# A change to a kernel

A Trainium2 kernel in raw Bass. Each change is traced through the code before it is run; then its result is given, and at the end why.

## The inputs

From the reference program:

~~~python
D_MODEL = 1024
BATCH = 1
SEQ = 512
DEPTH = 1
DEC_BATCH = 1
DEC_SEQ = 64
PAST_LEN = 256
CHUNK = 64
D_CONV = D_MODEL
CONV_A_WIDTH = 3
N_HEADS = 8
HEAD_K = 128
HEAD_V = 128
KEY_DIM = N_HEADS * HEAD_K
VAL_DIM = N_HEADS * HEAD_V
QKV_DIM = 2 * KEY_DIM + VAL_DIM
CONV_B_WIDTH = 4
D_FF = 4 * D_MODEL
N_ADA = 6
EPS = 1e-6
IN_SPLITS = (D_CONV, D_CONV, D_CONV, KEY_DIM, KEY_DIM, VAL_DIM, VAL_DIM, N_HEADS, N_HEADS, D_MODEL, D_MODEL)
D_IN = sum(IN_SPLITS)
kernel_name = 'hybrid_shortconv_gdn_stream_step'
_drawn_inputs = setup_inputs
def setup_inputs(seed: int = 0) -> dict:
    key = jax.random.key(seed)
    ks = jax.random.split(key, 32)
    nrm = lambda k, shape, s: jax.random.normal(k, shape, jnp.float32) * s
    L = DEPTH
    dt = jnp.exp(jax.random.uniform(ks[20], (L, N_HEADS), jnp.float32, np.log(1e-3), np.log(1e-1)))
    return {
        'x_prompt': nrm(ks[0], (BATCH, SEQ, D_MODEL), 1.0),
        'x_sample': nrm(ks[1], (DEC_BATCH, DEC_SEQ, D_MODEL), 1.0),
        'cache_conv_a': nrm(ks[2], (L, DEC_BATCH, CONV_A_WIDTH - 1, D_CONV), 1.0),
        'cache_conv_qkv': nrm(ks[3], (L, DEC_BATCH, CONV_B_WIDTH - 1, QKV_DIM), 1.0),
        'state_delta': nrm(ks[4], (L, DEC_BATCH, N_HEADS, HEAD_K, HEAD_V), 0.1),
        'c_prompt': nrm(ks[5], (BATCH, D_MODEL), 1.0),
        'c_sample': nrm(ks[6], (DEC_BATCH, D_MODEL), 1.0),
        'ada_w': nrm(ks[7], (L, D_MODEL, N_ADA * D_MODEL), D_MODEL ** -0.5),
        'ada_b': nrm(ks[8], (L, N_ADA * D_MODEL), 0.02),
        'norm1_g': 1.0 + nrm(ks[9], (L, D_MODEL), 0.02),
        'norm2_g': 1.0 + nrm(ks[10], (L, D_MODEL), 0.02),
        'w_in': nrm(ks[11], (L, D_MODEL, D_IN), D_MODEL ** -0.5),
        'conv_a_w': nrm(ks[12], (L, CONV_A_WIDTH, D_CONV), CONV_A_WIDTH ** -0.5),
        'conv_qkv_w': nrm(ks[13], (L, CONV_B_WIDTH, QKV_DIM), CONV_B_WIDTH ** -0.5),
        'a_log': jnp.log(jax.random.uniform(ks[14], (L, N_HEADS), jnp.float32, 1.0, 16.0)),
        'dt_bias': dt + jnp.log(-jnp.expm1(-dt)),
        'out_norm_g': 1.0 + nrm(ks[15], (L, HEAD_V), 0.02),
        'w_a_out': nrm(ks[16], (L, D_CONV, D_MODEL), D_CONV ** -0.5),
        'w_b_out': nrm(ks[17], (L, VAL_DIM, D_MODEL), VAL_DIM ** -0.5),
        'w_o': nrm(ks[18], (L, D_MODEL, D_MODEL), D_MODEL ** -0.5),
        'w_ff1': nrm(ks[19], (L, D_MODEL, D_FF), D_MODEL ** -0.5),
        'w_ff2': nrm(ks[21], (L, D_FF, D_MODEL), D_FF ** -0.5),
        'final_ada_w': nrm(ks[22], (D_MODEL, 2 * D_MODEL), D_MODEL ** -0.5),
        'final_ada_b': nrm(ks[23], (2 * D_MODEL,), 0.02),
        'final_norm_g': 1.0 + nrm(ks[24], (D_MODEL,), 0.02),
    }
def setup_inputs(seed=0):
    import zlib
    import numpy as np
    out = dict(_drawn_inputs(seed))
    spreads = {}
    factors = {'norm2_g': 4.569,
     'out_norm_g': 22.59,
     'final_norm_g': 28.458,
     'final_ada_b': 3.03,
     'cache_conv_a': 5.16}
    for name, (base, spread) in spreads.items():
        noise = np.random.default_rng([zlib.crc32(name.encode()), seed]).standard_normal(out[name].shape)
        drawn = base * np.exp(spread * noise) if base else spread * noise
        out[name] = __import__('jax').numpy.asarray(drawn.astype(out[name].dtype))
    for name, factor in factors.items():
        out[name] = (out[name] * factor).astype(out[name].dtype)
    return out
~~~

## The kernel

This version passes the check below. Parts that the changes do not touch are left out, as marked.

~~~python
import concourse.bass as bass
from concourse import mybir
from concourse.bass import ds
F32 = mybir.dt.float32
F32R = mybir.dt.float32r
ALU = mybir.AluOpType
ACT = mybir.ActivationFunctionType
P = 128
D = 1024
KT = D // P
TP, TS = 512, 64
T = TP + TS
HALF = T // 2
CH = 64
NCH = T // CH
H = 8
HP = H // 2
# ... lines 18 to 21 left out
NQKV = 24
# ... lines 23 to 28 left out
VEC = {}
# ... lines 30 to 34 left out
    VEC[_name] = (_at, _n)
    _at += _n
NVEC = _at
class Chain:
    def __init__(self, eng, sem):
        self.eng, self.sem, self.n, self.base = eng, sem, 0, 0
    def link(self, ins):
        ins.then_inc(self.sem, 1)
        self.n += 1
        self.wait()
    def wait(self):
        self.eng.wait_ge(self.sem, self.base + self.n)
    def note(self, ins):
        ins.then_inc(self.sem, 1)
        self.n += 1
# ... lines 50 to 57 left out
def build(nc, t_in, t_out):
    SB0 = -(-nc.sbuf_base // 32) * 32
    cur = [SB0]
    def sb(name, shape, dt=F32, at=None):
        size = 4
        for s in shape[1:]:
            size *= s
        size = -(-size // 32) * 32
        if at is None:
            at = cur[0]
            cur[0] += size
        return nc.alloc_sbuf_tensor_at(name, shape, dt, offset=at)
    def region(size):
        at = cur[0]
# ... lines 72 to 76 left out
    a_hi = sb("a_hi", [P, KT, T], F32R)
    a_lo = sb("a_lo", [P, KT, T], F32R)
# ... lines 79 to 81 left out
    r_q, r_k, r_v, r_u = region(TILE8), region(TILE8), region(TILE8), region(TILE8)
    qkv = sb("qkv", [P, NQKV, T], at=r_q)
    K, V = qkv[:, 8:16, :], qkv[:, 16:24, :]
    by_chunk = sb("by_chunk", [P, NQKV // 2, NCH, 2, CH], at=r_q)
# ... lines 86 to 95 left out
    ident = sb("ident", [P, P])
    ones = sb("ones", [P, P])
# ... lines 98 to 100 left out
    vecs = sb("vecs", [P, NVEC])
# ... lines 102 to 107 left out
    tokv = sb("tokv", [P, NCH, 12])
    tails = sb("tails", [P, 2, (WB - 1) * NQKV + (WA - 1) * KT])
# ... lines 110 to 112 left out
    xp = sb("xp", [P, 2, 584], at=r_xp)
    r_acc = region(2 * 584 * 4)
    acc = sb("acc", [P, 2, 584], at=r_acc)
    r_ds = cur[0]
    x_tok = sb("x_tok", [P, 5, D], at=r_ds)
    ab_raw = sb("ab_raw", [P, KT, CH], at=r_ds + 20480)
    ab_hi = sb("ab_hi", [P, KT, CH], F32R, at=r_ds + 22528)
    ab_lo = sb("ab_lo", [P, KT, CH], F32R, at=r_ds + 24576)
    vrows = sb("vrows", [P, 3, P], at=r_ds + 26624)
# ... lines 122 to 128 stand in the diff
    mm = sb("mm", [P, 2, 2, HP, CH], at=r_ds + 4096)
    qd = sb("qd", [P, H, CH], at=r_ds + 8192)
    dec = sb("dec", [P, 2, HP, CH], at=r_ds + 10240)
    at_ = sb("at", [P, 2, HP, CH], at=r_ds + 12288)
    kbe = sb("kbe", [P, H, CH], at=r_ds + 12288)
    qkt = sb("qkt", [P, 2, HP, CH], at=r_ds + 14336)
    p1 = sb("p1", [P, 2, HP, CH], at=r_ds + 16384)
    o_sq = sb("o_sq", [P, HP, P], at=r_ds + 16384)
    eg = sb("eg", [P, 2, H, CH], at=r_ds + 18432)
    kdt = sb("kdt", [P, HP, P], at=r_ds + 22528)
    vb = sb("vb", [P, HP, P], at=r_ds + 24576)
    nss, nln, nrm, cq = (sb(f"stat{i}", [P, NCH, HP], at=r_ds + 26624 + 160 * i) for i in range(4))
    st = sb("st", [P, H, P], at=r_ds + 27648)
    AS, FIN0 = 3, 3
    ada_w = sb("ada_w", [P, AS, 2 * D], at=r_ds)
    ada_sum = sb("ada_sum", [P, 2, 2 * D], at=r_ds)
    ada_half = sb("ada_half", [P, AS, D], at=r_ds + 16384)
    fin_vu = sb("fin_vu", [P, 4, 2 * D], at=r_v)
    fin_k = sb("fin_k", [P, 2 * D], at=r_k)
    og = [sb("og_0", [P, T], at=r_rows), sb("og_1", [P, T], at=r_ds + 29184)]
    rstd2 = sb("rstd2", [P, T], at=r_ds + 24576)
    shift = sb("shift", [P, 2, D], at=r_ds)
    final_b = sb("final_b", [P, D], at=r_ds + 8192)
    diag = sb("diag", [P, 2, P], at=r_ds + 12288)
    scaled_x = sb("scaled_x", [P, 2, T], at=r_ds + 13312)
    rstd3 = sb("rstd3", [P, 5], at=r_ds + 20480)
    tail_rows = [sb(f"tail_rows{g}", [P, P], at=r_ds + 29184 + 512 * g) for g in range(2)]
    assert r_ds + 32512 <= nc.sbuf_usable_end, (r_ds + 32512, nc.sbuf_usable_end)
    norm_buf = [xp[:, 0, 0:T], xp[:, 1, 0:T], acc[:, 0, 0:T], acc[:, 1, 0:T]]
    flat = xp[:, :, :].rearrange("p a b -> p (a b)")
# ... lines 159 to 162 left out
    dp = nc.alloc_psum_tensor("dp", [P, 4, 512], F32)
    B0, B1, B2, B3 = (dp[:, i, :] for i in range(4))
    x_spill = nc.dram_tensor("x_spill", [P, KT, T], F32, kind="Internal").ap()
    shift_row = nc.dram_tensor("shift_row", [2, D], F32, kind="Internal").ap()
    gate_e = nc.dram_tensor("gate_e", [1, NCH, H, CH], F32, kind="Internal").ap()
    gate_g = nc.dram_tensor("gate_g", [2, NCH, HP, CH], F32, kind="Internal").ap()
    S = {}
    for group in (
            "rows_in ab_in spilled x_back_in gates_spilled decs_in egs_in s_in s_out caches_out "
            "out_done consts zeros_ready pool_ready",
            "dve_own act_own pool_own",
            "h_free fin_full vecs_t vecs_done xt_ready xt_done ss_all rcol_done diag1_done rb_done ab0_row ada0_t mod_f cexp_done rstd_done t_done hi_split h_ready c_act "
            "ada0_used ada_row_sb ada_t mod_done ada_used ada_added ab_hi_done ab_split ab_ready row_a row_v "
# ... lines 176 to 182 stand in the diff
            "shift_out shift_in shift_done diag_done x_scaled sq_ready3 tot_done rstd3_done z_ready z_free z_done y_half y_act "
            "y_vec y_pool tail_t tail_sb",
    ):
        for name in group.split():
            S[name] = nc.alloc_semaphore(name)
# ... lines 188 to 192 left out
    def span_of(c):
        return slice(c * CH, c * CH + CH)
# ... lines 195 to 197 left out
    def wt(w, col, row=0):
        return w.rearrange("(k p) n -> p k n", p=P)[:, ds(row, KT) if not isinstance(row, int) else slice(row, row + KT),
                                                    ds(col, P)]
    ada_v = A["ada_w"][0].rearrange("(k p) n -> p k n", p=P)
# ... lines 202 to 208 stand in the diff
    block.__enter__()
    @block.sync
    def _(sp):
        for t in range(4):
            sp.dma_start(x_tok[:, t, :], A["x_prompt"][0][t * P:(t + 1) * P, :]).then_inc(x_full[t], 16)
        sp.dma_start(x_tok[0:TS, 4, :], A["x_sample"][0]).then_inc(x_full[4], 16)
# ... lines 215 to 229 left out
        with sp.Fori(1, NQKV // 4) as i:
            for j in range(4):
                load(4 * i + j, i, j, wt(w_in, C_QKV + j * P + i * (4 * P)))
        sp.wait_ge(S["row_a"], 3)
        for e in range(2):
            sp.dma_start(gate_g[e].rearrange("c m i -> m c i"),
                         rows[e:H:2, :].rearrange("p (c i) -> p c i", c=NCH)).then_inc(S["gates_spilled"], 16)
        sp.dma_start(gate_e[0].rearrange("c h i -> h c i"), row_e[0:H, :].rearrange("p (c i) -> p c i", c=NCH))\
            .then_inc(S["gates_spilled"], 16)
        def decays(g):
            c0, n = GROUPS[g]
            if g:
                sp.wait_ge(S["at_done"], g)
# ... lines 243 to 246 left out
        def grown(g):
            c0, n = GROUPS[g]
            sp.wait_ge(S["s_done"], c0 + 1)
# ... lines 250 to 290 left out
        sp.dma_start(t_out["y_s"][0], z_smp[0:TS, :]).then_inc(S["out_done"], 16)
# ... lines 292 to 295 left out
    def _(pool):
        ch = Chain(pool, S["pool_own"])
# ... lines 298 to 306 left out
        ch.link(pool.affine_select(out=ident[:, :], in_=ident[:, :], compare_op=ALU.not_equal, fill=1.0, base=0,
                                   pattern=[[-1, P]], channel_multiplier=1))
# ... lines 309 to 314 left out
        with nc.allow_non_contiguous_dma(reason="16 columns"):
            pool.dma_start(ab_raw[:, :, 0:8], v[:, :, C_AB:C_AB + 8]).then_inc(S["ab_in"], 16)
            pool.dma_start(ab_raw[:, :, 32:40], v[:, :, C_AB + 8:C_AB + 16]).then_inc(S["ab_in"], 16)
            pool.dma_start(bias[0:H, 0:1], A["dt_bias"].rearrange("l h -> h l")).then_inc(S["ab_in"], 16)
            pool.dma_start(bias[0:H, 1:2], A["a_log"].rearrange("l h -> h l")).then_inc(S["ab_in"], 16)
        pool.memset(o_ss[:, 0:1], 0.0).then_inc(S["acc_free"], 2)
        pool.memset(o_ss[:, 1:2], 0.0).then_inc(S["tails_done"], 2)
        pool.memset(o_ss[:, 2:3], 0.0).then_inc(S["o_free"], 1)
# ... lines 323 to 350 left out
        def conv_edge(i, b):
            n = 2 * i + b
            pool.wait_ge(S["acc_free"], n + 1)
            pool.tensor_copy(xp[:, b, 515:518], cache_v[:, n, :]).then_inc(S["pads_done"], 1)
            pool.wait_ge(S["bank_free"], n + 1 + 2)
            pool.tensor_copy(tails_v[:, 0, n, :], xp[:, b, 512:515])
            pool.tensor_copy(tails_v[:, 1, n, :], xp[:, b, 579:582]).then_inc(S["tails_done"], 1)
# ... lines 358 to 375 left out
        def blocks(g, levels):
            n = GROUPS[g][1]
            for l in levels:
                if l == 0:
                    pool.wait_ge(S["at_done"], g + 1)
# ... lines 381 to 387 left out
        pool.wait_ge(S["conv_done"], NQKV)
        pool.wait_ge(S["acc_free"], NQKV + 2)
# ... lines 390 to 396 left out
        pool.wait_ge(S["s_done"], KT + 1)
# ... lines 398 to 402 left out
        pool.wait_ge(S["s_done"], NCH + 1)
        pool.dma_start(t_out["s_s"][0, 0].rearrange("h k v -> k h v"), st[:, :, :]).then_inc(S["s_out"], 16)
        pool.wait_ge(S["o_free"], NCH + 1)
# ... lines 406 to 444 left out
    def _(pe):
        T_ = nc.tensor
        def products(n, b, hi, lo, ready=None, start=0, k0=0, k1=KT, freed=None):
            if k0 == 0:
                pe.wait_ge(S["w_lo_done"], n + 1)
                pe.wait_ge(S["bank_free"], n + 1)
            for k in range(k0, k1):
                if ready:
                    pe.wait_ge(S[ready], start + k + 1)
                for wp, ap in ((w_hi, hi), (w_hi, lo), (w_lo, hi)):
                    for h in range(2):
                        last = T_.matmul(gp[:, 2 * b + h, 0:HALF], wp[:, b, k, :],
                                         ap[:, k, h * HALF:(h + 1) * HALF],
                                         start=(k == 0 and wp is w_hi and ap is hi),
                                         stop=(k == KT - 1 and wp is w_lo))
                if freed and k < KT - 1:
                    last.then_inc(S[freed], 1)
            if k1 == KT:
                last.then_inc(S["tile_done"], 1)
# ... lines 464 to 524 left out
        for t in range(4):
            T_.matmul(gp[:, 2, t * P:(t + 1) * P], ones[:, :], diag1[:, t, :], start=True, stop=True)
        T_.matmul(gp[:, 3, 0:TS], ones[0:TS, :], diag1[0:TS, 4, 0:TS], start=True, stop=True).then_inc(S["rb_done"], 1)
# ... lines 528 to 530 left out
        def ada_columns(bank, src, n):
            pe.wait_ge(S["ada_row_sb"], n)
            for s in range(4):
                last = T_.transpose(bank[:, s * P:(s + 1) * P], src[:, s * P:(s + 1) * P], ident[:, :])
# ... lines 535 to 541 left out
        def gate_rows(k):
            for wp, ap in ((ab_hi, a_hi), (ab_hi, a_lo), (ab_lo, a_hi)):
                for h, bank in enumerate((B1, B2)):
                    last = T_.matmul(bank[0:CH, 0:HALF], wp[:, k, :], ap[:, k, h * HALF:(h + 1) * HALF],
                                     start=(k == 0 and wp is ab_hi and ap is a_hi),
                                     stop=(k == KT - 1 and wp is ab_lo))
            if k == KT - 1:
                last.then_inc(S["ab_ready"], 1)
# ... lines 550 to 567 stand in the diff
            for c in range(NCH):
                for p in range(2):
                    sel = ident[:, :].rearrange("p (q r) -> p q r", q=4)[:, 0:3, p:H:2]
# ... lines 571 to 588 stand in the diff
        def o_turn(c):
            pe.wait_ge(S["o_normed"], c + 1)
            for hp in range(HP):
                last = T_.transpose(B0[:, hp * P:(hp + 1) * P], o_tok[:, hp, :], ident[:, :])
            last.then_inc(S["o_turned"], 1)
        def group_scores(g):
            c0, n = GROUPS[g]
            pe.wait_ge(S["acc_free"], 2 * KT + 2)
            pe.wait_ge(S["s_done"], c0 + 1)
            if c0:
                o_turn(c0 - 1)
            for e in range(n):
                for p, hp, h, b, o in heads:
                    last = T_.matmul((B2, B3)[e][b, hp * P:(hp + 1) * P], Kc[:, hp, c0 + e, p, :],
                                     by_chunk[:, hp:2 * HP:HP, c0 + e, p, :], start=True, stop=True)
            last.then_inc(S["kkqk_ready"], 1)
        def group_heads(g):
            return [(e, 4 * e + hp, p, hp, b, o) for e in range(GROUPS[g][1]) for p, hp, h, b, o in heads]
        def first_inverse(g):
            pe.wait_ge(S["mt_done"], g + 1)
            for e, at, p, hp, b, o in group_heads(g):
                T_.matmul(B2[b, at * CH:(at + 1) * CH], mm[b, 0, e, hp, :], id64[b, :], start=True, stop=True)
                last = T_.matmul(B3[o, at * CH:(at + 1) * CH], id64[b, :], mm[b, 0, e, hp, :], start=True, stop=True)
            last.then_inc(S["m0_ready"], 1)
            if g == 0:
                pe.wait_ge(S["nln_done"], 1)
# ... lines 615 to 617 left out
                last.then_inc(S["nrm_ready"], 1)
# ... lines 619 to 636 left out
        def token_products(g, e):
            c = GROUPS[g][0] + e
            pe.wait_ge(S["acc_free"], NQKV + 2)
            pe.wait_ge(S["m_done"], (g + 1) * NEXP)
            pe.wait_ge(S["s_done"], c + 1)
# ... lines 642 to 644 left out
            pe.wait_ge(S["qd_done"], c + 1)
# ... lines 646 to 653 left out
            pe.wait_ge(S["kbe_done"], c + 1)
            pe.wait_ge(S["o_free"], GROUPS[g][0] + 1)
# ... lines 656 to 669 left out
        def o_product(g, e):
# ... lines 671 to 677 left out
            for p, hp, h, b, o in heads:
                bank = (B2, B3)[p]
# ... lines 680 to 691 left out
        def mixed(g, n0, tiles, steps):
            k = 0
            for at, step, args in steps + ((tiles * KT, None, ()),):
                while k < at:
                    products(n0 + k // KT, k // KT % 2, a_hi, a_lo, k0=k % KT, k1=k % KT + 1)
# ... lines 697 to 701 left out
            mixed(g, N_MIX + 8 * g, 8, tuple((at + late, step, args) for at, step, args in PAIR))
        mixed(KT // 2, N_TAIL, 4, SINGLE)
        o_turn(KT)
        def ada_reduce(r):
            pe.wait_ge(S["ada_row_sb"], 2 * r + 1)
# ... lines 707 to 713 stand in the diff
            if k == 0:
                pe.wait_ge(S["ada_row_sb"], 7)
            if k < FIN0:
                pe.wait_ge(late_full[k], 16 * ((4 * KT - k + AS - 1) // AS + 1))
                w = ada_w[:, k, :]
# ... lines 719 to 721 left out
            for j in range(4):
                last = T_.matmul(B2[32 * j:32 * j + 2, :], c_act[:, k, :], w[:, 512 * j:512 * j + 512],
                                 start=(k == 0), stop=(k == KT - 1))
            last.then_inc(S["ada_used"], 1)
        for n in range(N_TAIL + 4, N_WA):
            products(n, n % 2, a_hi, a_lo, freed="h_free" if n == N_WA - 1 else None)
            if n == N_WA - 3:
                ada_reduce(1)
            elif n == N_WA - 2:
                ada_columns(B3, mrow_l, 4)
        def total(m):
            pe.wait_ge(S["added"], (m + 1) * (KT - 2))
            for b in range(2):
# ... lines 735 to 738 left out
                for h, bank in enumerate((B0, B1)):
# ... lines 740 to 766 left out
        def to_tokens(f):
# ... lines 768 to 772 left out
            T_.transpose(dp[0:TS, 2 + f % 2, 0:P], scaled_x[:, f % 2, TP:T], ident[:, :]).then_inc(S["z_ready"], 1)
# ... lines 774 to 806 left out
        pe.wait_ge(S["tails_done"], 2 + NQKV + KT)
        for g in range(2):
            T_.transpose(dp[0:nt, 2 + g, 0:P], tails[:, g, :], ident[:, :]).then_inc(S["tail_t"], 1)
# ... lines 810 to 827 left out
    def _(act):
        AC = nc.scalar.activation
        ch = Chain(act, S["act_own"])
        def w_split(n, group, j):
            act.wait_ge(raw_full[j], 16 * (group + 1))
            AC(w_hi[:, j % 2, :, :], w_raw[:, j, :, :], ACT.Copy).then_inc(S["w_hi_done"], 1)
        def bank(b):
# ... lines 835 to 862 left out
        ch.link(AC(rstd_col, ms1, ACT.Ln, bias=bias[:, 2:3], scale=1.0 / D))
        AC(rstd_col, rstd_col, ACT.Exp, scale=-0.5).then_inc(S["rcol_done"], 1)
        act.wait_ge(S["vecs_done"], 1)
        a0 = VEC["c_p"][0]
        AC(scales[:, 2].rearrange("p k g -> p (k g)"), vecs[:, a0:a0 + 2 * KT], ACT.Exp, scale=-1.0).then_inc(S["cexp_done"], 1)
# ... lines 868 to 874 left out
        AC(ab_hi[:, :, :], ab_raw[:, :, :], ACT.Copy).then_inc(S["ab_hi_done"], 1)
        w_split(0, 0, 0)
        act.wait_ge(S["rb_done"], 1)
        AC(rstd1[:, :], gp[:, 2:4, :].rearrange("p b c -> p (b c)")[:, 0:T], ACT.Copy).then_inc(S["rstd_done"], 1)
        def ada_rows(bk, dst, n, r):
            act.wait_ge(S["ada_used"], n)
            AC(dst[:, :], bk[:, :], ACT.Copy).then_inc(S["ada_row_sb"], 1)
# ... lines 882 to 887 left out
        def modulated(k, r, b0, f):
# ... lines 889 to 891 left out
            AC(a_hi[:, f, :], t, ACT.Copy).then_inc(S["hi_split"], 1)
# ... lines 893 to 901 left out
        def gates(part):
# ... lines 903 to 908 left out
            elif part == 1:
                ln_exp()
                ch.note(AC(bias[0:H, 4:5], bias[0:H, 1:2], ACT.Exp))
                ch.link(AC(ab_e[0:CH, :], ab_sb[0:CH, :], ACT.Abs))
                ch.link(AC(ab_e[0:CH, :], ab_e[0:CH, :], ACT.Exp, scale=-1.0))
                AC(ab_e[0:CH, :], ab_e[0:CH, :], ACT.Ln, bias=ones[0:CH, 0:1])
                AC(bias[0:H, 5:6], bias[0:H, 4:5], ACT.Copy, scale=-1.0).then_inc(S["row_a"], 1)
            elif part == 2:
                act.wait_ge(S["row_v"], 1)
                AC(rows[32:32 + H, :], ab_sp[32:32 + H, :], ACT.Exp, scale=-1.0)
                AC(row_b[0:H, :], ab_sp[32:32 + H, :], ACT.Exp, scale=-1.0)
                act.wait_ge(S["row_v"], 2)
                AC(row_e[0:H, :], rows[0:H, :], ACT.Exp).then_inc(S["row_a"], 1)
                AC(rows[64:64 + H, :], row_g[0:H, :], ACT.Exp).then_inc(S["row_a"], 1)
        def qkv_in(n, group, j):
            b = j % 2
            act.wait_ge(S["tile_done"], n + 1)
            act.wait_ge(S["tails_done"], n + 1)
            AC(xp[:, b, 3:3 + HALF], gp[:, 2 * b, 0:HALF], ACT.Copy)
            AC(xp[:, b, 3 + HALF:3 + TP], gp[:, 2 * b + 1, 0:TP - HALF], ACT.Copy)
            AC(xp[:, b, 6 + TP:6 + T], gp[:, 2 * b + 1, TP - HALF:HALF], ACT.Copy).then_inc(S["bank_free"], 1)
            w_split(n + 2, group + (j + 2) // 4, (j + 2) % 4)
        def qkv_out(n, b, m, side):
            act.wait_ge(S["conv_done"], n + 1)
            AC(by_chunk[:, m, 0:KT, side, :], acc[:, b, 0:TP].rearrange("p (c i) -> p c i", i=CH), ACT.Silu)
            AC(by_chunk[:, m, KT, side, :], acc[:, b, TP + 3:T + 3], ACT.Silu).then_inc(S["acc_free"], 1)
        for n in range(4):
            qkv_in(n, 0, n)
# ... lines 937 to 956 stand in the diff
        def evac(n, b, out, func=ACT.Copy, scale=1.0, also=None, value=0):
            act.wait_ge(S["tile_done"], n + 1)
            if also:
                act.wait_ge(S[also], value)
            AC(halves(out), bank(b), func, scale=scale).then_inc(S["bank_free"], 1)
        def decay(g):
            n = GROUPS[g][1]
            act.wait_ge(S["dd_done"], g + 1)
            AC(dec[:, 0:n], dec[:, 0:n], ACT.Exp).then_inc(S["dec_done"], 1)
        def step_copy(g, l):
            n = GROUPS[g][1]
            act.wait_ge(S["p1_ready"], g * NEXP + l)
            AC(p1[:, 0:n].rearrange("p c h i -> p (c h i)"), B3[:, 0:n * HP * CH], ACT.Copy).then_inc(S["p1_done"], 1)
        def out_norm(c):
            act.wait_ge(S["o_ready"], c + 1)
            for hp in range(HP):
                ch.note(AC(o_sq[:, hp, :], B1[:, hp * P:(hp + 1) * P], ACT.Square, accum_out=o_ss[:, hp:hp + 1]))
            ch.wait()
            for hp in range(HP):
                ch.note(AC(o_ss[:, HP + hp:HP + hp + 1], o_ss[:, hp:hp + 1], ACT.Ln, bias=cq[:, c, hp:hp + 1],
# ... lines 977 to 979 left out
        def out_turned(c):
            act.wait_ge(S["o_turned"], c + 1)
            AC(Qc[:, :, c], B0.rearrange("p (h e i) -> p h e i", h=HP, e=2), ACT.Copy).then_inc(S["o_free"], 1)
        ln_exp()
        decay(0)
        act.wait_ge(S["nss_done"], 1)
        ch.link(AC(nln[:, :, :], nss[:, :, :], ACT.Ln))
        AC(nln[:, :, :], nln[:, :, :], ACT.Exp, scale=0.5).then_inc(S["nln_done"], 1)
        act.wait_ge(S["spilled"], 16)
        act.wait_ge(S["tails_done"], NQKV + 2)
# ... lines 990 to 1020 left out
        act.wait_ge(S["tails_done"], 2 + NQKV + KT)
# ... lines 1022 to 1035 left out
        def u_split(t):
# ... lines 1037 to 1040 left out
            AC(a_hi[:, t, :], U[:, t, :], ACT.Copy).then_inc(S["u_hi"], 1)
        def tail4(i, last=False):
# ... lines 1043 to 1060 left out
        def og_hi(t, e):
            act.wait_ge(S["og_done"], t + 1)
            AC(b_hi[:, t, :], og[e][:, :], ACT.Copy).then_inc(S["og_hi"], 1)
# ... lines 1064 to 1073 left out
        with act.Fori(0, 2) as i:
            for j in range(4):
# ... lines 1076 to 1079 left out
                AC(a_hi[:, 4 * i + j, :], acc[:, b, 0:T], ACT.Copy).then_inc(S["y_hi"], 1)
        ada_rows(B2, mrow_l, 2 * KT, 2)
        def z_out(f):
# ... lines 1083 to 1085 left out
            AC(z_smp[0:TS, c], dp[0:TS, 2 + f % 2, 0:P], ACT.Copy).then_inc(S["z_free"], 1)
        def squared(t, n, m):
# ... lines 1088 to 1090 left out
            AC(acc[:, min(t, 1), 0:T], xT[:, t, :], ACT.Square).then_inc(S["squared"], 1)
# ... lines 1092 to 1097 left out
        rstd(rstd2[:, :], (B0, B1), "ss_all", 1, 1.0 / D).then_inc(S["rstd_done"], 1)
# ... lines 1099 to 1101 left out
        def ff1(q, n0):
            with act.Fori(0, 2) as i:
                for j in range(4):
# ... lines 1105 to 1108 left out
                    AC(f_hi[q % 2][:, t, :], acc[:, b, 0:T], ACT.Copy).then_inc(S["f_hi_done"], 1)
# ... lines 1110 to 1120 left out
        for g in range(2):
            nt = (WB - 1) * NQKV + (WA - 1) * KT
            act.wait_ge(S["tail_t"], g + 1)
            AC(tail_rows[g][0:nt, :], dp[0:nt, 2 + g, 0:P], ACT.Copy).then_inc(S["tail_sb"], 1)
        for t in range(KT - 1):
# ... lines 1126 to 1137 left out
            AC(scaled_x[:, t % 2, TP:T], xT[:, t, TP:T], ACT.Copy, scale=scales[:, 2, t, 1:2]).then_inc(S["x_scaled"], 1)
        def last_evac(part):
            c0, c1 = (0, CUT)[part], (CUT, T)[part]
            act.wait_ge(S["tile_done"], N_ALL + part)
            AC(xp[:, 1, c0:c1], gp[:, 2 + part, 0:c1 - c0], ACT.Copy).then_inc(S["bank_free"], 1)
        def last_squared(part):
            c0, c1 = (0, CUT)[part], (CUT, T)[part]
            act.wait_ge(S["tmp_free"], 2 + 11 * KT + part)
            AC(acc[:, 1, c0:c1], xT[:, KT - 1, c0:c1], ACT.Square).then_inc(S["squared"], 1)
# ... lines 1147 to 1151 left out
        last = slice((KT - 1) * P, D)
# ... lines 1153 to 1159 left out
        AC(z_tok[:, 0:3, last], dp[:, 1, 0:CUT].rearrange("p (t j) -> p t j", t=3), ACT.Copy).then_inc(S["z_free"], 1)
# ... lines 1161 to 1164 left out
        AC(z_tok[:, 3, last], dp[:, 3, P:2 * P], ACT.Copy)
        AC(z_smp[0:TS, last], dp[0:TS, 3, 0:P], ACT.Copy).then_inc(S["z_free"], 1)
    @block.vector
    def _(dve):
        V_ = nc.vector
        TT, TS_, STT = V_.tensor_tensor, V_.tensor_scalar, V_.scalar_tensor_tensor
        ch = Chain(dve, S["dve_own"])
        GR = ((0, slice(0, TP)), (1, slice(TP, T)))
        def lo_split(n, j):
            dve.wait_ge(S["w_hi_done"], n + 1)
            TT(w_lo[:, j % 2, :, :], w_raw[:, j, :, :], w_hi[:, j % 2, :, :].bitcast(F32), ALU.subtract)\
                .then_inc(S["w_lo_done"], 1)
        dve.wait_ge(S["consts"], 2)
# ... lines 1178 to 1183 stand in the diff
                dve.wait_ge(S["xt_ready"], 2 * t + q + 1)
                V_.tensor_copy(xT[:, 4 * q:4 * q + 4, t * P:(t + 1) * P],
                               gp[:, 2 * (t % 2) + q, :].rearrange("p (f i) -> p f i", f=4)).then_inc(S["xt_done"], 1)
        dve.wait_ge(S["xt_ready"], 9)
        V_.tensor_copy(xT[:, :, TP:T], gp[:, 0, :].rearrange("p (f i) -> p f i", f=KT)).then_inc(S["xt_done"], 1)
        dve.wait_ge(S["vecs_t"], 1)
        V_.tensor_copy(vecs[:, :], B3[:, 0:NVEC]).then_inc(S["vecs_done"], 1)
        dve.wait_ge(S["rcol_done"], 1)
        for t in range(5):
            n = P if t < 4 else TS
            TS_(diag1[0:n, t, 0:n], ident[0:n, 0:n], rstd_col[0:n, t:t + 1], None, ALU.mult).then_inc(S["diag1_done"], 1)
        dve.wait_ge(S["cexp_done"], 1)
        e = scales[:, 2].rearrange("p k g -> p (k g)")
        ch.link(TS_(e, e, 1.0, None, ALU.add))
        ch.link(V_.reciprocal(e, e))
        a0 = VEC["c_p"][0]
        TT(c_act[:, :, :].rearrange("p k g -> p g k"), vecs[:, a0:a0 + 2 * KT].rearrange("p (g k) -> p g k", g=2),
           e.rearrange("p (g k) -> p g k", g=2), ALU.mult).then_inc(S["c_act"], 1)
        def columns(r, bk, bias_name, b0):
            dve.wait_ge(S["ada_t"], r)
            a0 = VEC[bias_name][0] + b0
            src = bk.rearrange("p (s j q) -> p j s q", s=4, j=4)[:, :, :, 0:2]
            bs = vecs[:, a0:a0 + 16].rearrange("p (j s) -> p j s", j=4).unsqueeze(3).to_broadcast([P, 4, 4, 2])
# ... lines 1207 to 1222 left out
        def norm(rstd, k):
            for f in range(KT):
# ... lines 1225 to 1229 left out
                TT(a_lo[:, f, :], norm_buf[f % 4], a_hi[:, f, :].bitcast(F32), ALU.subtract)\
                    .then_inc(S["h_ready"], 1)
        def first_columns(f):
            dve.wait_ge(S["ada0_t"], f + 1)
            a0 = VEC["ada_b"][0]
            bs = vecs[:, a0 + f:a0 + 16:KT].unsqueeze(2).to_broadcast([P, 2, 2])
            ch.link(TT(mod[:, 0, f:16:KT, :], B3[:, 0:4].rearrange("p (e g) -> p e g", e=2), bs, ALU.add))
# ... lines 1237 to 1242 left out
        for f in range(KT):
            first_columns(f)
            sample(0, f)
            if f + 2 < KT:
                scaled(rstd1, 0, f + 2)
            dve.wait_ge(S["hi_split"], f + 1)
            TT(a_lo[:, f, :], norm_buf[f % 4], a_hi[:, f, :].bitcast(F32), ALU.subtract).then_inc(S["h_ready"], 1)
# ... lines 1250 to 1256 stand in the diff
                ch.note(V_.memset(cmask[0:H, :], 1.0))
                ch.link(STT(ab_sp[0:CH, :], ab_sb[0:CH, :], 0.0, ab_e[0:CH, :], ALU.max, ALU.add))
                ch.note(V_.memset(cmask[0:H, :].rearrange("p (c i) -> p c i", i=CH)[:, :, 0:1], 0.0))
                TS_(row_g[0:H, :], ab_sp[0:H, :], bias[0:H, 5:6], None, ALU.mult).then_inc(S["row_v"], 1)
                dve.wait_ge(S["row_v"], 1)
                ch.wait()
                ch.link(V_.tensor_tensor_scan(rows[0:H, :], cmask[0:H, :], row_g[0:H, :], 0.0, ALU.mult, ALU.add))
                rv = rows[0:H, :].rearrange("p (c i) -> p c i", i=CH)
                TT(row_g[0:H, :].rearrange("p (c i) -> p c i", i=CH), rv[:, :, CH - 1:CH].to_broadcast([H, NCH, CH]),
                   rv, ALU.subtract).then_inc(S["row_v"], 1)
        c0 = VEC["conv_qkv_w"][0]
        cw = vecs[:, c0:c0 + WB * NQKV].rearrange("p (j n) -> p j n", j=WB)
        W = TP + 3 + TS
        def conv(n, j, last=False):
# ... lines 1271 to 1275 left out
            dve.wait_ge(S["acc_free"], n + 1)
            ch.link(TS_(acc[:, b, 0:W], xp[:, b, 0:W], cw[:, 0, ds(n, 1)], None, ALU.mult))
            for tap in range(1, WB):
                ins = STT(acc[:, b, 0:W], xp[:, b, tap:tap + W], cw[:, tap, ds(n, 1)], acc[:, b, 0:W],
# ... lines 1280 to 1289 left out
        V_.memset(st[:, :, :], 0.0).then_inc(S["s_done"], 1)
        with dve.Fori(1, NQKV // 4 - 1) as i:
# ... lines 1292 to 1294 left out
            ch.end(NQKV // 4 - 2)
        def tok(c, n, q):
            return tokv[:, c:c + n, 4 * q:4 * q + 4].unsqueeze(3)
        def decay(g):
            c0, n = GROUPS[g]
            dve.wait_ge(S["decs_in"], 32 * (g + 1))
            ch.link(TT(dec[:, 0:n], dec[:, 0:n], tok(c0, n, 0).to_broadcast([P, n, HP, CH]), ALU.subtract))
            flat = dec[:, 0:n].rearrange("p c h i -> p (c h) i")
            TT(flat, flat, neg[:, :].unsqueeze(1).to_broadcast([P, n * HP, CH]), ALU.add).then_inc(S["dd_done"], 1)
        for j in range(4):
            conv(NQKV - 4 + j, j, j == 3)
            if j == 1:
                dve.wait_ge(S["tok_t"], 1)
                V_.tensor_copy(tokv[:, :, :], B2[:, 0:NCH * 12].rearrange("p (c q) -> p c q", q=12))\
                    .then_inc(S["tok_done"], 1)
            elif j == 2:
# ... lines 1311 to 1318 stand in the diff
        ch.link(V_.reciprocal(nrm[:, :, :], nss[:, :, :]))
        TT(tokv[:, :, 4:8], tokv[:, :, 4:8], nrm[:, :, :], ALU.mult).then_inc(S["row_v"], 1)
        V_.memset(bias[:, 7:8], 0.0).then_inc(S["u_done"], 1)
        dve.wait_ge(S["row_v"], 3)
        def scaled_decay(g):
            c0, n = GROUPS[g]
            dve.wait_ge(S["dec_done"], g + 1)
            ch.link(TT(at_[:, 0:n], dec[:, 0:n], tok(c0, n, 1).to_broadcast([P, n, HP, CH]), ALU.mult))
        def scores(g):
            n = GROUPS[g][1]
            dve.wait_ge(S["kkqk_ready"], g + 1)
            v = dp[:, 2:2 + n, :].rearrange("p c (h e i) -> p c h e i", h=HP, e=2)
            TT(at_[:, 0:n], v[:, :, :, 1, :], at_[:, 0:n], ALU.mult).then_inc(S["at_done"], 1)
# ... lines 1332 to 1341 left out
        def first_copy(g):
            n = GROUPS[g][1]
            dve.wait_ge(S["m0_ready"], g + 1)
            V_.tensor_copy(inverses(n), both(n)).then_inc(S["m0_done"], 1)
# ... lines 1346 to 1353 left out
        def with_state(g, e):
# ... lines 1355 to 1359 left out
            TT(kbe[:, :, :].rearrange("p (m s) i -> p m s i", s=2), Kc[:, :, c], eg[:, e].rearrange("p (m s) i -> p m s i", s=2), ALU.mult).then_inc(S["kbe_done"], 1)
            TT(qd[:, :, :].rearrange("p (m s) i -> p m s i", s=2), Qc[:, :, c], eg[:, e].rearrange("p (m s) i -> p m s i", s=2), ALU.mult).then_inc(S["qd_done"], 1)
        def heads(bank):
            return bank.rearrange("p (h d) -> p h d", h=HP)
        def rhs(g, e):
# ... lines 1365 to 1368 left out
            TT(vb[:, :, :], vb[:, :, :], heads(B0), ALU.subtract).then_inc(S["rhs_done"], 1)
            dve.wait_ge(S["kt_ready"], c + 1)
            TT(kdt[:, :, :], heads(B2), tok(c, 1, 2)[:, 0].to_broadcast([P, HP, P]), ALU.mult).then_inc(S["kdt_done"], 1)
        def new_values(c):
            dve.wait_ge(S["vn_ready"], c + 1)
            TT(vn[:, :, :], heads(B3), tok(c, 1, 1)[:, 0].to_broadcast([P, HP, P]), ALU.mult).then_inc(S["vn_done"], 1)
        def state(g, e):
            c = GROUPS[g][0] + e
            dve.wait_ge(S["ds_ready"], c + 1)
            for h in range(H):
                hp, bk = h // 2, (B2, B3)[h % 2]
                last = STT(st[:, h, :], st[:, h, :], eg[:, e, h, CH - 1:CH], bk[:, hp * P:(hp + 1) * P], ALU.mult, ALU.add)
            last.then_inc(S["s_done"], 1)
            dve.wait_ge(S["s_done"], c + 2)
# ... lines 1383 to 1390 left out
        def product(i):
            dve.wait_ge(S["bank_free"], N_MIX + 4 * i + 1 + 3)
            dve.wait_ge(S["pads_a"], i + 1)
            dve.wait_ge(S["tails_done"], 2 + NQKV + i)
            TT(acc[:, 0, 2:2 + TP], xp[:, 0, 0:TP], xp[:, 1, 0:TP], ALU.mult)
            TT(acc[:, 0, 4 + TP:4 + T], xp[:, 0, TP:T], xp[:, 1, TP:T], ALU.mult).then_inc(S["prod_done"], 1)
# ... lines 1397 to 1402 left out
        def gated(i):
# ... lines 1404 to 1406 left out
            TT(U[:, i, TP:T], acc[:, 1, TP + 2:T + 2], xp[:, 0, TP:T], ALU.mult).then_inc(S["u_done"], 1)
        for g in range(KT // 2):
# ... lines 1409 to 1412 left out
            if g == 0:
                dve.wait_ge(S["nrm_ready"], 1)
# ... lines 1415 to 1459 left out
        dve.wait_ge(S["s_in"], 16)
        rhs(g, 0)
        new_values(KT)
        lo_split(N_TAIL + 4, 0)
# ... lines 1464 to 1471 stand in the diff
            dve.wait_ge(late_full[m % AS], 16 * (m // AS + 1))
            if m == 2 * KT:
                dve.wait_ge(S["ada_used"], KT)
            for g in range(2):
                out, w = ada_sum[:, g, c:c + D], ada_half[:, m % AS, :]
# ... lines 1477 to 1485 left out
        for j in range(3):
# ... lines 1487 to 1490 left out
            if j == 2:
                columns(1, B3, "ada_b", 16).then_inc(S["mod_done"], 1)
        for t in range(KT):
            dve.wait_ge(S["u_hi"], t + 1)
            TT(a_lo[:, t, :], U[:, t, :], a_hi[:, t, :].bitcast(F32), ALU.subtract).then_inc(S["u_split"], 1)
# ... lines 1496 to 1498 left out
        dve.wait_ge(S["o_free"], NCH + 1)
        for t in range(KT):
            b, n = t % 2, N_WA + t
            dve.wait_ge(S["bank_free"], n + 1 + 2)
            STT(xT[:, t, :], xT[:, t, :], 1.0, xp[:, b, 0:T], ALU.add, ALU.mult).then_inc(S["tmp_free"], 1)
# ... lines 1504 to 1516 left out
        V_.memset(B2, 0.0).then_inc(S["ada_row_sb"], 1)
        for t in range(KT):
# ... lines 1519 to 1528 left out
            TT(a_lo[:, t, :], acc[:, b, 0:T], a_hi[:, t, :].bitcast(F32), ALU.subtract).then_inc(S["y_split"], 1)
# ... lines 1530 to 1536 left out
        for t in range(KT):
# ... lines 1538 to 1544 left out
            if t == 2:
# ... lines 1546 to 1548 left out
                V_.memset(B2, 0.0).then_inc(S["ada_row_sb"], 1)
# ... lines 1550 to 1555 left out
        def ff1(q, n0):
            with dve.Fori(0, 2) as i:
                for j in range(4):
                    n, b, t = n0 + 4 * i + j, j % 2, 4 * i + j
                    dve.wait_ge(S["bank_free"], n + 1 + 2)
                    STT(acc[:, b, 0:T], xp[:, b, 0:T], 0.0, xp[:, b, 0:T], ALU.max, ALU.mult).then_inc(S["tmp_free"], 1)
# ... lines 1562 to 1605 left out
        last_residual(1, TP, T).then_inc(S["tmp_free"], 1)
# ... lines 1607 to 1610 left out
        STT(z_smp[0:TS, :], z_smp[0:TS, :], rstd3[0:TS, 4:5], shift[0:TS, 1, :], ALU.mult, ALU.add).then_inc(S["y_vec"], 1)
# ... lines 1612 to 1634 left out
~~~

## The check

Each version is built for the chip and then run in the instruction-level simulator with its race detector on. The run must end, and the outputs must be finite and agree with the reference within bounds. A version can fail by a data race, a semaphore race, a deadlock, NaN or inf, wrong values, a read of memory that it has not written, or a refusal by the build. The simulator fills memory that was never written with NaN and refuses most reads of bytes that still belong to an earlier tile. The race detector takes semaphore waits and drains, with what follows from them, as order. Queue order serves between TensorE's matmuls and transposes, except in the row-tile case below; on another engine it does not order a compute instruction's write after an earlier compute instruction's read, whatever the distance. It also counts as data races, when nothing orders them, two engines on one PSUM bank and 32-partition quadrant, reads included; two matmuls from different row tiles of one tiling mode into one bank and quadrant; and two Pool instructions in which different Q7 cores both read or both write the same 16 partitions, the cores being counted from each operand's start partition. A wait on an engine's compute instruction covers its earlier compute instructions. Most reads of SBUF or PSUM bytes last written under another tensor's name are refused, padding included.

## Change 1, to the kernel above

~~~diff
--- before.py
+++ after.py
@@ -122,7 +122,8 @@
     mrow = sb("mrow", [P, 2, 2, P], at=r_ds + 28160)
     rstd1 = sb("rstd1", [P, T], at=r_ds + 30208)
     ab_sb, ab_e, ab_sp, row_g, row_e, row_b, cmask = (sb(f"row{i}", [P, T], at=r_ds + i * T * 4) for i in range(7))
-    sq = [sb(f"sq{i}", [P, 2 * H, CH], at=r_ds + at) for i, at in enumerate((0, 4096, 12288, 22528))]
+    sq = sb("sq", [P, 4, T], at=r_u)
+    sq_rows = sb("sq_rows", [P, T], at=r_u + 4 * T * 4)
     nb = sb("nb", [P, 2, 2, HP, CH], at=r_ds)
     vn = sb("vn", [P, HP, P], at=r_ds)
     o_tok = sb("o_tok", [P, HP, P], at=r_ds)
@@ -176,7 +177,7 @@
             "tok_t tok_done",
             "w_hi_done w_lo_done tile_done bank_free",
             "pads_done tails_done acc_free conv_done prod_done u_done prod_free pads_a u_hi u_split",
-            "o_free s_done sq_ready ss_ready nss_done nln_done nrm_ready dd_done dec_done kbe_done qd_done kkqk_ready at_done "
+            "o_free s_done sq_ready ss_ready ss_rows ss_tok one_done nss_done nln_done nrm_ready dd_done dec_done kbe_done qd_done kkqk_ready at_done "
             "nb_done mt_done m0_ready m0_done p1_ready p1_done x_ready m_done tr_ready ks_ready kt_ready rhs_done "
             "kdt_done vn_ready vn_done o_ready o_rstd o_normed o_turned ds_ready",
             "tmp_free og_done og_hi og_split y_done y_hi y_split squared added f_hi_done f_split",
@@ -202,7 +203,7 @@
     fin_v = A["final_ada_w"].rearrange("(k p) n -> p k n", p=P)
     def fin_w(k):
         return fin_k[:, :] if k == FIN0 else fin_vu[:, k - FIN0 - 1, :]
-    one_of = vecs[:, VEC["pad"][0]:VEC["pad"][0] + 3]
+    one_of = vecs[:, VEC["pad"][0]:VEC["pad"][0] + 7]
     def vec(name, j=0):
         return vecs[:, VEC[name][0] + j:VEC[name][0] + j + 1]
     block = nc.Block()
@@ -550,18 +551,24 @@
         two_products(0, a_hi, a_lo, "h_ready", 0, gate_rows, ahead=next_columns)
         for n in (2, 3):
             products(n, n % 2, a_hi, a_lo)
-        with pe.Fori(1, KT // 2) as i:
-            for j in range(4):
-                products(4 * i + j, j % 2, a_hi, a_lo)
-        stats = B1[:, 0:8 * NCH].rearrange("p (c g h) -> p c g h", c=NCH, g=2)
-        def squares(c):
-            pe.wait_ge(S["sq_ready"], c + 1)
-            for g in range(2):
-                for hp in range(HP):
-                    for p in range(2):
-                        last = T_.matmul(stats[64 * p:64 * p + 64, c, g, hp:hp + 1], sq[c % 4][:, H * g + 2 * hp + p, :],
-                                         ones[:, 0:1], start=True, stop=True)
+        def square_rows(q):
+            if q == 0:
+                pe.wait_ge(S["row_a"], 1)
+                pe.wait_ge(S["one_done"], 2)
+            pe.wait_ge(S["sq_ready"], 4 * q + 4)
+            for bank, c in ((B0, slice(0, TP)), (B1, slice(TP, T))):
+                for j in range(4):
+                    last = T_.matmul(bank[32 * j:32 * j + 4, 0:c.stop - c.start], one_of[:, 3 - q:7 - q], sq[:, j, c],
+                                     start=(q == 0), stop=(q == 3))
             last.then_inc(S["ss_ready"], 1)
+        def token_squares():
+            pe.wait_ge(S["ss_rows"], 1)
+            for c in range(NCH):
+                for p in range(2):
+                    sel = ident[:, :].rearrange("p (b e r) -> p e r b", b=2, e=2)[:, p, 0:4, :]
+                    last = T_.matmul(B1[64 * p:64 * p + 64, 2 * P + 8 * c:2 * P + 8 * c + 8].rearrange("p (r b) -> p r b", b=2),
+                                     sq_rows[:, c * CH:(c + 1) * CH], sel, start=True, stop=True)
+            last.then_inc(S["ss_tok"], 1)
         def token_rows():
             pe.wait_ge(S["row_a"], 3)
             pe.wait_ge(S["pool_ready"], 1)
@@ -571,18 +578,14 @@
                     last = T_.matmul(B2[64 * p:64 * p + 64, 12 * c:12 * c + 12].rearrange("p (q h) -> p q h", q=3),
                                      rows[:, c * CH:(c + 1) * CH], sel, start=True, stop=True)
             last.then_inc(S["tok_t"], 1)
-        for n in range(2 * KT, NQKV):
-            k = 0
-            for c in range(2 * (n - 2 * KT - 2), min(2 * (n - 2 * KT - 2) + 2, NCH)):
-                if c < 0:
-                    continue
-                at = 3 + 3 * (c % 2)
-                products(n, n % 2, a_hi, a_lo, k0=k, k1=at)
-                squares(c)
-                k = at
-            products(n, n % 2, a_hi, a_lo, k0=k)
-            if n == NQKV - 4:
+        for n in range(4, NQKV):
+            products(n, n % 2, a_hi, a_lo)
+            if n % 4 == 2 and n < NQKV - 2:
+                square_rows((n - 6) // 4)
+            elif n == NQKV - 4:
                 token_rows()
+            elif n == NQKV - 3:
+                token_squares()
         pe.wait_ge(S["tok_done"], 1)
         half = [slice(0, 64), slice(64, 128)]
         heads = [(p, hp, 2 * hp + p, half[p], half[1 - p]) for hp in range(HP) for p in range(2)]
@@ -707,7 +710,7 @@
             pe.wait_ge(S["ada_added"], 4 * KT * r)
             for g in range(2):
                 for j in range(4):
-                    last = T_.matmul(B2[32 * j:32 * j + 2, :], one_of[:, 1 - g:3 - g], ada_sum[:, g, 512 * j:512 * j + 512],
+                    last = T_.matmul(B2[32 * j:32 * j + 2, :], one_of[:, 3 - g:5 - g], ada_sum[:, g, 512 * j:512 * j + 512],
                                      start=(g == 0), stop=(g == 1))
             last.then_inc(S["ada_used"], KT)
         def ada_late(k):
@@ -937,20 +940,22 @@
             if n:
                 qkv_out(n - 1, (n - 1) % 2, (n - 1) // 2, (n - 1) % 2)
             gates(n)
-        def chunk_squares(c):
-            act.wait_ge(S["acc_free"], 2 * KT + 2)
-            if c >= 4:
-                act.wait_ge(S["ss_ready"], c - 3)
-            AC(sq[c % 4].rearrange("p (m e) i -> p m e i", e=2), by_chunk[:, 0:H, c], ACT.Square).then_inc(S["sq_ready"], 1)
-        with act.Fori(1, KT // 2) as i:
-            for j in range(4):
-                qkv_in(4 * i + j, i, j)
-                qkv_out(4 * i + j - 1, (j - 1) % 2, 2 * i + (j - 1) // 2, (j - 1) % 2)
-        for n in range(2 * KT, NQKV):
+        def square(t):
+            act.wait_ge(S["acc_free"], t + 1 + 2)
+            if t >= 4:
+                act.wait_ge(S["ss_ready"], t // 4)
+            AC(sq[:, t % 4, :].rearrange("p (c i) -> p c i", i=CH), by_chunk[:, t // 2, :, t % 2, :], ACT.Square)\
+                .then_inc(S["sq_ready"], 1)
+        for n in range(4, NQKV):
             qkv_in(n, n // 4, n % 4)
             qkv_out(n - 1, (n - 1) % 2, (n - 1) // 2, (n - 1) % 2 if n <= 2 * KT else n % 2)
-            for c in range(2 * (n - 2 * KT), min(2 * (n - 2 * KT) + 2, NCH)):
-                chunk_squares(c)
+            for t in ((0, 1, 2) if n == 4 else (n - 2,)):
+                if t < 2 * KT:
+                    square(t)
+            if n == NQKV - 5:
+                act.wait_ge(S["ss_ready"], 4)
+                AC(sq_rows[:, 0:TP], B0, ACT.Copy)
+                AC(sq_rows[:, TP:T], B1[:, 0:TS], ACT.Copy).then_inc(S["ss_rows"], 1)
         qkv_out(NQKV - 1, 1, NQKV // 2 - 1, 0)
         def free(n, group, j):
             w_split(n + 2, group + (j + 2) // 4, (j + 2) % 4)
@@ -1178,6 +1183,7 @@
         ch.link(TT(one4, ident[:, 0:2], ident[:, 32:34], ALU.add))
         ch.link(TT(one4, one4, ident[:, 64:66], ALU.add))
         ch.link(TT(one4, one4, ident[:, 96:98], ALU.add))
+        V_.memset(B1, 0.0).then_inc(S["one_done"], 1)
         V_.memset(B0, 0.0).then_inc(S["ada_row_sb"], 2)
         for t in range(4):
             for q in range(2):
@@ -1250,7 +1256,9 @@
             if f == 2:
                 lo_split(1, 1)
         dve.wait_ge(S["h_ready"], KT)
-        ch.link(V_.memset(xp[:, :, 0:3], 0.0))
+        ch.note(V_.memset(xp[:, :, 0:3], 0.0))
+        ch.link(V_.memset(one_of, 0.0))
+        V_.memset(one_of[:, 3:4], 1.0).then_inc(S["one_done"], 1)
         def gates(part):
             if part == 1:
                 dve.wait_ge(S["row_a"], 1)
@@ -1311,8 +1319,8 @@
                 dve.wait_ge(S["tok_done"], 1)
                 decay(0)
         dve.wait_ge(S["row_a"], 3)
-        dve.wait_ge(S["ss_ready"], NCH)
-        stats = B1[:, 0:8 * NCH].rearrange("p (c g h) -> p c g h", c=NCH, g=2)
+        dve.wait_ge(S["ss_tok"], 1)
+        stats = B1[:, 2 * P:2 * P + 8 * NCH].rearrange("p (c g h) -> p c g h", c=NCH, g=2)
         TS_(nss[:, :, :], stats[:, :, 1, :], EPS, None, ALU.add)
         TS_(cq[:, :, :], stats[:, :, 0, :], P * EPS, P * EPS * EPS, ALU.mult, ALU.add).then_inc(S["nss_done"], 1)
         dve.wait_ge(S["nss_done"], 1)
@@ -1464,8 +1472,6 @@
         state(g, 0)
         o_scaled(KT)
         lo_split(N_TAIL + 5, 1)
-        ch.note(V_.memset(one_of[:, 0:3:2], 0.0))
-        ch.link(V_.memset(one_of[:, 1:2], 1.0))
         V_.memset(B2, 0.0).then_inc(S["ada_row_sb"], 1)
         def ada_piece(m):
             k, c = m // 2 % KT, m % 2 * D
~~~

### Trace

1. Hunks in order.
- SBUF: four `sq` tiles in `r_ds` go. `sq` [P,4,576] and `sq_rows` [P,576] appear at `r_u`.
- Semaphores: `ss_rows`, `ss_tok`, `one_done` are added.
- `one_of` grows from 3 to 7 columns of `vecs`.
- PE: the loop over n=4..15 is unrolled. `squares` is replaced by `square_rows` (B0, B1) and `token_squares` (B1 columns 256..327).
- PE: `ada_reduce` takes `one_of[:, 3-g:5-g]`.
- ACT: the loop is unrolled. `chunk_squares` becomes `square(t)`, and a copy of B0/B1 to `sq_rows` is added.
- DVE: a B1 memset is added, `one_of` is written early, `stats` moves and the wait becomes `ss_tok`, and the late `one_of` memsets go.

2. Space at `r_u`. `TILE8` is one 8×576 fp32 tile, 18432 bytes: `qkv` has 24 tiles from `r_q` and `by_chunk` has 12·9·2·64·4 = 55296 bytes, exactly the first three regions. `sq` takes 9216 bytes and `sq_rows` 2304, so 11520 fits in the fourth. Neither touches `by_chunk`.

3. Could another live tensor stand at `r_u` during n=4..21? Users there include `U`, written by `gated`, and `fin_vu`, which reaches from `r_v` into it; both come later. The place of `xT` is in left-out lines. The printed `act.wait_ge(S["spilled"], 16)` comes only before the later phase, so an `xT` in this region would be a hazard. No printed line places it there; this remains an unseen point.

4. Does `U` overwrite the squares too soon? DVE passes `dve.wait_ge(S["ss_tok"], 1)` before `gated`. That increment is on the last PE read of `sq_rows`, and covers the earlier PE reads of `sq`. The ACT writes precede them through `sq_ready` and `ss_rows`. The reuse is ordered.

5. Selector values. DVE zeroes seven columns, `ch.link` waits, then column 3 becomes 1 with `one_done` reaching 2. For q=0 the slice 3:7 is [1,0,0,0]. For q=3 the slice 0:4 is [0,0,0,1]. Row 32j+q therefore receives tile 4q+j. In `ada_reduce`, g=0 takes 3:5 = [1,0] and g=1 takes 2:4 = [0,1], the same pair as before. PE reaches `ada_reduce` long after `one_done` 2.

6. Is the pad seven columns wide? The `VEC` table is left out. The old slice proves only three. With a narrower pad the memset would reach another vector, so this is the second unseen point. The memset of the whole follows the `vecs` copy on DVE and the link for `h_ready`. The DVE waits on PE and ACT results between the `vecs` copy and this memset separate the two writes.

7. Accumulation. `start=(q == 0)` clears bank × quadrant once for each j, since 32j names a different quadrant. q=1,2,3 then add. Between n=6 and n=18 the printed PE code puts only `products` on `gp`. `gate_rows` on B1 is earlier in PE order, and `row_a` ≥ 1 comes after ACT has copied its result into `ab_sb`. `token_rows` uses B2. `token_squares` clears B1's bits with its starts, but all sums are finished and the Trainium skill's PSUM page says the clear leaves data alone.

8. Are the unselected PSUM rows written and finite? `sq_rows` copies all 128 partitions. B0 was memset before its first use. B1 is now memset too, so its partitions 64..127 hold zeros, and later matmuls leave finite sums. The identity selector multiplies finite values by zero. Does the B1 memset collide with PE? PE's use of B1 in `gate_rows` waits on `h_ready`, a later DVE instruction, which covers the memset. Some early PE lines are left out; the printed ones use `gp`, while `vecs` and first columns come through B3.

9. Index mapping. `sel` takes ident columns 64b+32p+r. Row 64b+32p+r is j=2b+p, q=r, hence tile 4r+2b+p. It lands in column 2r+b on partitions 64p. The reader needs tile 8g+2hp+p at 4g+hp; with 4g+hp = 2r+b these agree. For example tile 13 (g=1, hp=2, p=1) has q=3, j=1, b=0, column 6 = 4+2. The output shape [64,4,2] matches `sel`. Columns 256..327 are inside the 512-column bank.

10. Source tiles. `qkv_out` writes tile t<16 to m=t//2, side t%2. `square(t)` reads `by_chunk[:, t // 2, :, t % 2, :]`, shape [P,9,64], into 576 columns. `acc_free` starts at 2, so `t + 1 + 2` means that tile t has been written. At n=4 tiles 0..3 are out and t=0,1,2 are squared; at n=17, t=15.

11. Deadlock on the four slots? ACT n=6 squares t=4 and waits `ss_ready` ≥ 1. PE runs `products(6)` then `square_rows(0)`, needing `sq_ready` 4, which ACT gave at n=5. `products(6)` needs tile 4 evacuated and weights of tile 6: the evacuation and the high half come from `qkv_in(4)`, the low half from DVE's `lo_split`. Middle: t=8 at ACT n=10 waits 2; PE gives it after `products(10)`, needing t=7 from ACT n=9. Last: PE n=18 needs 16 squares, given at ACT n=17. ACT n=19 waits 4, then raises `ss_rows`, and PE asks for it at n=21. No cycle forms. Slot reuse is covered by `t // 4`.

12. ACT reads B0/B1 after `ss_ready` 4. PE's next access to B1 is after `ss_rows`, and B0 is not printed as written before that. No bank conflict appears. DVE reads `stats` after `ss_tok`. PE waits for `nln_done`, which follows `nss_done`, at g=0; the PE lines behind it are partly left out.

13. Removed waits. ACT's old `acc_free` 2·KT+2 and `ss_ready` waits protected only the old squares. The unrolled `qkv_out` arguments equal the old ones: n=4 gives b=1, m=1, side 1; n=15 gives m=7, side 0. DVE's later `V_.memset(B2, 0.0)` loses only the neighbours on `one_of`. The extra `ch.note` is covered by the next `ch.link`.

14. Operands. fp32 moving width is 512 for B0 and 64 for B1. Stationary widths are 4 and 64, at output starts 32j and 64p. ACT writes SBUF from PSUM. All are legal. Three more semaphores are added, and the full total is not printed.

15. Weighing: the riskiest new accesses are the squares in `r_u`, closed toward `U` by the `ss_tok` wait, and the seven-column pad, whose width is unseen. The printed lines give consistent indices, order and counts, so a pass is forecast.

Verdict before the run: it passes the check (chance of passing: 77 in 100).

### Result

The version passed the check. It also gave the right result on a Trainium2 chip.

## Why change 1 passed

A near version failed with a data race:

~~~text
PsumBankConflict: PSUM bank conflict (core 0): PE WRITE(dp) and the earlier DVE READ(dp) both use PSUM bank 7, partitions 0-31, and nothing orders them: the earlier instruction is DVE instruction #201 and engine PE is only synchronized with DVE instructions through #188.
Prior Instruction I-12995 : DVE TensorScalarPtr out=[dt.float32@stat3_118_set:[[36, 128], [1, 36]]] in=[dt.float32@dp_set+1536:[[2048, 128], [8, 9], [1, 4]], 0.000128, 0.000000000128] op0=AluOpType.mult reverse0=False op1=AluOpType.add reverse1=False apply_transpose=False is_tensor_scalar_addr=False is_scalar_tensor_tensor=False is_tensor_tensor_scan=False negate_second_output=False  update:S[nss_done]++1
[cut]
~~~

From that version to this one:

~~~diff
--- before.py
+++ after.py
@@ -567,5 +567,5 @@
                 for p in range(2):
                     sel = ident[:, :].rearrange("p (b e r) -> p e r b", b=2, e=2)[:, p, 0:4, :]
-                    last = T_.matmul(B3[64 * p:64 * p + 64, 8 * c:8 * c + 8].rearrange("p (r b) -> p r b", b=2),
+                    last = T_.matmul(B1[64 * p:64 * p + 64, 2 * P + 8 * c:2 * P + 8 * c + 8].rearrange("p (r b) -> p r b", b=2),
                                      sq_rows[:, c * CH:(c + 1) * CH], sel, start=True, stop=True)
             last.then_inc(S["ss_tok"], 1)
@@ -1321,5 +1321,5 @@
         dve.wait_ge(S["row_a"], 3)
         dve.wait_ge(S["ss_tok"], 1)
-        stats = B3[:, 0:8 * NCH].rearrange("p (c g h) -> p c g h", c=NCH, g=2)
+        stats = B1[:, 2 * P:2 * P + 8 * NCH].rearrange("p (c g h) -> p c g h", c=NCH, g=2)
         TS_(nss[:, :, :], stats[:, :, 1, :], EPS, None, ALU.add)
         TS_(cq[:, :, :], stats[:, :, 0, :], P * EPS, P * EPS * EPS, ALU.mult, ALU.add).then_inc(S["nss_done"], 1)
~~~

The easiest place to break was the bank that holds the per-token sums. DVE reads `stats` for `nss` and `cq` after waiting on `ss_tok`. PE, once past `tok_done`, meets no printed wait on those reads before `group_scores`, which writes `(B2, B3)[e]`. The writes to B2 and B3 in `first_inverse` come after `pe.wait_ge(S["mt_done"], g + 1)`, whose increment is in left-out lines.

Keeping the sums in B1, `2 * P + 8 * c`, leaves them out of all those writes. A printed PE wait that surely covers the reads is `pe.wait_ge(S["nln_done"], 1)`, after the first writes of `first_inverse`. ACT signals `nln_done` after waiting on `nss_done`, which the `cq` instruction increments, and that covers the `nss` read before it. B1's next writer is in left-out lines.

The near version had `B3[64 * p:64 * p + 64, 8 * c:8 * c + 8]` and read `B3[:, 0:8 * NCH]`. Its message names the `cq` read (`dp_set+1536`, `update:S[nss_done]++1`) in bank 7, with PE synchronized with DVE only through #188, before #201. The PE writer is cut; it is likely a `group_scores` matmul into B3. The deciding rule is the check's, and the PSUM page has it too: two engines on one bank and quadrant need an order. The near version on a chip: not run; that page calls such an overlap a hardware error.

The trace in hindsight. The forecast was right. Step 12 came nearest to the deciding point: it puts the DVE read after `ss_tok` and names `nln_done` after `nss_done`. It does not say that `group_scores` writes B2 and B3 ahead of that wait, which makes B1 the safe choice, and the last step ranks other risks higher. Steps 3 and 6 rested on left-out lines, the place of `xT` and the width of the pad. Step 7 relied on an unprinted copy into `ab_sb`, and step 12 on unprinted PE lines. The pass shows that none of these fails the check. The recounts hold: 11520 of 18432 bytes, columns 256 to 327, tile 13 at column 6, and `square_rows` at n = 6, 10, 14, 18.

To carry over. When a result moves to a shared PSUM bank, list the next writes to that bank by another engine and find the wait that covers the last read. A free column range in the bank is not enough.
